# A change to a kernel

A Trainium2 kernel in Tile. Each change is traced through the code before it is run; then its result is given, and at the end why.

## The inputs

From the reference program:

~~~python
D_MODEL = 1024
BATCH = 1
SEQ = 256
DEPTH = 2
RET_HEADS = 4
RET_QK_DIM = 128
RET_V_DIM = 256
RET_CHUNK = 128
SB_HEADS = 8
SB_HEAD_DIM = 128
SB_BLOCK = 128
D_FF = 4 * D_MODEL
ROPE_BASE = 10000.0
NORM_EPS = 1e-6
GN_EPS = 1e-5
RET_QK = RET_HEADS * RET_QK_DIM
RET_V = RET_HEADS * RET_V_DIM
SB_W = SB_HEADS * SB_HEAD_DIM
IN_SIZES = (RET_QK, RET_QK, RET_V, RET_V, SB_W, SB_W, SB_W, D_MODEL, D_MODEL)
D_IN = RET_QK * 2 + RET_V * 2 + SB_W * 3 + D_MODEL * 2
kernel_name = 'hybrid_retention_stickbreaking_gated'
_drawn_inputs = setup_inputs
def setup_inputs(seed: int = 0) -> dict:
    key = jax.random.key(seed)
    ks = jax.random.split(key, 10)
    f32 = jnp.float32
    x = jax.random.normal(ks[0], (BATCH, SEQ, D_MODEL), f32)
    w_in = jax.random.normal(ks[1], (DEPTH, D_MODEL, D_IN), f32) * D_MODEL ** -0.5
    p_ret = jax.random.normal(ks[2], (DEPTH, RET_V, D_MODEL), f32) * RET_V ** -0.5
    p_sb = jax.random.normal(ks[3], (DEPTH, SB_W, D_MODEL), f32) * SB_W ** -0.5
    w_out = jax.random.normal(ks[4], (DEPTH, D_MODEL, D_MODEL), f32) * D_MODEL ** -0.5
    w_up = jax.random.normal(ks[5], (DEPTH, D_MODEL, D_FF), f32) * D_MODEL ** -0.5
    w_down = jax.random.normal(ks[6], (DEPTH, D_FF, D_MODEL), f32) * D_FF ** -0.5
    g_mix = 1.0 + 0.02 * jax.random.normal(ks[7], (DEPTH, D_MODEL), f32)
    g_mlp = 1.0 + 0.02 * jax.random.normal(ks[8], (DEPTH, D_MODEL), f32)
    g_final = 1.0 + 0.02 * jax.random.normal(ks[9], (D_MODEL,), f32)
    return {'x': x, 'w_in': w_in, 'p_ret': p_ret, 'p_sb': p_sb, 'w_out': w_out,
            'w_up': w_up, 'w_down': w_down, 'g_mix': g_mix, 'g_mlp': g_mlp,
            'g_final': g_final}
def setup_inputs(seed=0):
    import zlib
    import numpy as np
    out = dict(_drawn_inputs(seed))
    spreads = {}
    factors = {'g_mix': 2.77, 'g_final': 8.088, 'g_mlp': 2.85}
    for name, (base, spread) in spreads.items():
        noise = np.random.default_rng([zlib.crc32(name.encode()), seed]).standard_normal(out[name].shape)
        drawn = base * np.exp(spread * noise) if base else spread * noise
        out[name] = __import__('jax').numpy.asarray(drawn.astype(out[name].dtype))
    for name, factor in factors.items():
        out[name] = (out[name] * factor).astype(out[name].dtype)
    return out
~~~

## The kernel

This version passes the check below. Lines that stand in the diff are not repeated here, as marked.

~~~python
import math
from contextlib import ExitStack
import numpy as np
import concourse.bass as bass
import concourse.tile as tile
from concourse import mybir
from concourse._compat import with_exitstack
F32 = mybir.dt.float32
F32R = mybir.dt.float32r
BF16 = mybir.dt.bfloat16
AF = mybir.ActivationFunctionType
ALU = mybir.AluOpType
PSUM = bass.MemoryType.PSUM
P = 128
D = 1024
S = 256
DEPTH = 2
KT = D // P
RH = 4
SH = 8
D_FF = 4 * D
NORM_EPS = 1e-6
GN_EPS = 1e-5
NEG = -1e30
OFF = {}
_o = 0
for _n, _w in (("q_r", 512), ("k_r", 512), ("v_r", 1024), ("g_r", 1024), ("q_s", 1024),
               ("k_s", 1024), ("v_s", 1024), ("g_a", 1024), ("g_b", 1024)):
    OFF[_n] = _o
    _o += _w
LOOKAHEAD = 3
WARM = 9
RAW_AHEAD = 2
class WeightStream:
    def __init__(self, nc, pools, units):
        self.nc = nc
        self.raw_pool, self.hi_pool, self.lo_pool = pools
        self.units = units
        self.raw = []
        self.parts = {}
        self.split = 0
        self.pos = 0
    def load(self, pieces=1, between=lambda j: None):
        u = len(self.raw)
        t = self.raw_pool.tile([P, 4, 512], F32, tag="raw", name=f"raw{u}")
        src = self.units[u].rearrange("(k p) n -> p k n", p=P)
        n = 4 // pieces
        for j in range(pieces):
            self.nc.sync.dma_start(out=t[:, j * n:(j + 1) * n, :], in_=src[:, j * n:(j + 1) * n, :])
            between(j)
        self.raw.append(t)
    def _split(self, h):
        src = self.raw[h // 2][:, 2 * (h % 2):2 * (h % 2) + 2, :]
        hi = self.hi_pool.tile([P, 2, 512], F32R, tag="hi", name=f"whi{h}")
        lo = self.lo_pool.tile([P, 2, 512], F32R, tag="lo", name=f"wlo{h}")
        for sl in ((slice(0, 1), slice(1, 2)) if h < 2 else (slice(0, 2),)):
            self.nc.scalar.copy(out=hi[:, sl], in_=src[:, sl])
            self.nc.vector.tensor_tensor(out=lo[:, sl], in0=src[:, sl], in1=hi[:, sl].bitcast(F32),
                                         op=ALU.subtract)
        self.parts[h] = (hi, lo)
    def ahead(self, h):
        while self.split < min(h + 1 + LOOKAHEAD, 2 * len(self.units)):
            while len(self.raw) < min(self.split // 2 + 1 + RAW_AHEAD, len(self.units)):
                self.load()
            self._split(self.split)
            self.split += 1
    def take(self):
        h = self.pos
        self.ahead(h)
        self.pos += 1
        return self.parts.pop(h)
@with_exitstack
def kernel_body(ctx, tc, x, w_in, p_ret, p_sb, w_out, w_up, w_down, g_mix, g_mlp, g_final,
                      c_sq, c_tab, c_decay, out):
    nc = tc.nc
    const = ctx.enter_context(tc.tile_pool(name="const", bufs=1))
    big = ctx.enter_context(tc.tile_pool(name="big", bufs=1))
    raw_pool = ctx.enter_context(tc.tile_pool(name="raw", bufs=3))
    hi_pool = ctx.enter_context(tc.tile_pool(name="hi", bufs=4))
    lo_pool = ctx.enter_context(tc.tile_pool(name="lo", bufs=4))
    wk = ctx.enter_context(tc.tile_pool(name="wk", bufs=2))
    small = ctx.enter_context(tc.tile_pool(name="small", bufs=2))
    psA = ctx.enter_context(tc.tile_pool(name="psA", bufs=4, space=PSUM))
    psB = ctx.enter_context(tc.tile_pool(name="psB", bufs=4, space=PSUM))
    units = []
    def add(w, r0, c0):
        units.append(w[r0:r0 + 512, c0:c0 + 512])
    def add_cols(w, c0, n):
        for c in range(c0, c0 + n, 512):
            add(w, 0, c)
            add(w, 512, c)
    for l in range(DEPTH):
        for n, wd in (("q_s", 1024), ("k_s", 1024), ("v_s", 1024), ("q_r", 512), ("k_r", 512),
                      ("v_r", 1024), ("g_r", 1024), ("g_a", 1024), ("g_b", 1024)):
            add_cols(w_in[l], OFF[n], wd)
        for c in (0, 512):
            for w in (p_sb[l], p_ret[l]):
                add(w, 0, c)
                add(w, 512, c)
        add_cols(w_out[l], 0, D)
        for g in range(4):
            add_cols(w_up[l], g * 1024, 1024)
# ... lines 103 to 109 stand in the diff
    ws = WeightStream(nc, (raw_pool, hi_pool, lo_pool), units)
    tc.keep_in_program_order(nc.scalar.preload_act_table_set("natural_log_exp_and_others"))
    nc.scalar.dma_start(out=gn[0:16, :], in_=g_mix.rearrange("l (k p) -> (l k) p", p=P))
    nc.scalar.dma_start(out=gn[16:32, :], in_=g_mlp.rearrange("l (k p) -> (l k) p", p=P))
# ... lines 114 to 120 stand in the diff
    ws.load(2)
    ws.load()
    cst = const.tile([P, 2, P], F32, name="cst")
    nc.sync.dma_start(out=cst, in_=c_sq[:, 1:3, :])
    tri_f, ones = cst[:, 0, :], cst[:, 1, :]
    tab = const.tile([P, 2, S], F32, name="tab")
    nc.sync.dma_start(out=tab, in_=c_tab)
    dec = const.tile([P, RH + 1, S], F32, name="dec")
    nc.sync.dma_start(out=dec, in_=c_decay)
    warm = wk.tile([P, 512], F32, tag="t2", name="warm").bitcast(BF16)[:, 0:512]
    nc.vector.memset(warm, 0.0)
    wps = psA.tile([P, 512], F32, tag="a", name="wps")
    for _ in range(WARM):
        nc.tensor.matmul(wps, lhsT=warm[:, 0:P], rhs=warm, start=True, stop=True)
    gps = psA.tile([P, 512], F32, tag="a", name="gps")
# ... lines 136 to 152 stand in the diff
        r = small.tile([P, 8], F32, tag="r", name="r")
        nc.gpsimd.tensor_tensor(out=r[:, :n], in0=v[:, :n], in1=half[:, :n], op=ALU.pow)
        return r
    def rstd_rows(r):
        dg = wk.tile([P, 2, S], F32, tag="t1", name="dg")[:, 0, :]
        for t in range(2):
            nc.vector.tensor_scalar(dg[:, t * P:(t + 1) * P], ident, r[:, t:t + 1], None, ALU.mult)
        bc = psB.tile([P, 512], F32, tag="b", name="bc")
        nc.tensor.matmul(bc[:, :S], lhsT=ones, rhs=dg, start=True, stop=True)
# ... lines 162 to 191 stand in the diff
                st = first and kk == 0 and o % 2 == 0
                sp = last and kk == 1
                nc.tensor.matmul(dst, lhsT=whi[:, kk, cols], rhs=ahi, start=st, stop=False,
                                 skip_group_check=True)
                nc.tensor.matmul(dst, lhsT=whi[:, kk, cols], rhs=alo, start=False, stop=False,
                                 skip_group_check=True)
                nc.tensor.matmul(dst, lhsT=wlo[:, kk, cols], rhs=ahi, start=False, stop=sp,
# ... lines 199 to 223 stand in the diff
        t2 = wk.tile([P, 2, S], F32, tag="t2", name="t2")
        nc.vector.tensor_tensor(out=t1, in0=src, in1=cr[:, None, :].to_broadcast([P, 2, S]), op=ALU.mult)
        for a, b in ((0, 64), (64, 0)):
# ... lines 227 to 245 stand in the diff
    trir = const.tile([P, P], F32R, name="trir")
# ... lines 247 to 270 stand in the diff
                rcs = small.tile([P, 2], F32, tag="rcs", name="rcs")
                nc.vector.tensor_scalar(rcs, rc[:, 0:2], P ** -0.5, None, ALU.mult)
                cr = wk.tile([P, S], F32, tag="cr", name="cr", bufs=1)
                sr = wk.tile([P, S], F32, tag="sr", name="sr", bufs=1)
                nc.vector.tensor_tensor(out=cr, in0=tab[:, 0, :], in1=rb, op=ALU.mult)
                nc.vector.tensor_tensor(out=sr, in0=tab[:, 1, :], in1=rb, op=ALU.mult)
# ... lines 277 to 295 stand in the diff
            nc.vector.scalar_tensor_tensor(out=lo, in0=src, scalar=rc[:, t:t + 1], in1=hi.bitcast(F32),
                                           op0=ALU.mult, op1=ALU.subtract)
        banks0 = cols512(half_T, h, norm_tick)
        state["evac"] = lambda: evac_q(0, banks0)
        evac_q(1, cols512(half_T, h, norm_tick))
        rc, rb, rcs = state["rc"], state["rb"], state["rcs"]
# ... lines 302 to 335 stand in the diff
                nc.vector.scalar_tensor_tensor(out=two(dst, w), in0=two(src, w), scalar=rcs[:, t:t + 1],
                                               in1=neg[:, None, 0:w].to_broadcast([P, 2, w]), op0=ALU.mult,
                                               op1=ALU.add)
            e = wk.tile([P, 768], F32, tag="e", name="e")
            nc.scalar.activation(e, z, AF.Abs)
            nc.scalar.activation(e, e, AF.Exp, scale=-1.0)
            nc.scalar.activation(e, e, AF.Ln, bias=1.0)
            nc.vector.scalar_tensor_tensor(out=e, in0=z, scalar=0.0, in1=e, op0=ALU.max, op1=ALU.add)
            sk[i] = (z, parts(e, 768))
        def st1(i):
            z, lp = sk[i]
# ... lines 347 to 379 stand in the diff
                    hd, rem = divmod(i - lag, step)
                    if rem == 0 and 0 <= hd < n:
                        fn(hd)
                yield
        def ticker(gen):
            def tick():
                try:
                    next(gen)
                except StopIteration:
                    pass
            return tick
        tc.keep_in_program_order(nc.scalar.preload_act_table_set("natural_log_exp_and_others"))
# ... lines 392 to 398 stand in the diff
            for i, b in enumerate(banks):
                hd = slice(o + 2 * i, o + 2 * i + 2)
# ... lines 401 to 409 stand in the diff
                nc.scalar.activation(gr[:, t, c * 512:(c + 1) * 512], banks[t], AF.Identity,
                                     scale=rc[:, t:t + 1])
        for _ in sg:
            pass
        for c in range(2):
# ... lines 415 to 421 stand in the diff
            nc.tensor.matmul(sp[:, 0:S], lhsT=qk[:, RH + hd, 0:P], rhs=qk[:, hd, :], start=True, stop=False,
                             skip_group_check=True)
            nc.tensor.matmul(sp[:, S:384], lhsT=qk[:, RH + hd, P:S], rhs=qk[:, hd, P:S], start=False, stop=True,
                             skip_group_check=True)
            sc = wk.tile([P, 768], F32, tag="e", name="sc")[:, 0:384]
            for a, b in ((0, 256), (256, 384)):
                nc.vector.tensor_tensor(out=sc[:, a:b], in0=sp[:, a:b], in1=dec[:, hd, 0:b - a], op=ALU.mult)
            rt[hd] = parts(sc, 384)
        def rt1(hd):
# ... lines 431 to 443 stand in the diff
                nc.vector.bn_stats(out=st[:, t, :], in_=op[:, t * S:(t + 1) * S])
                nc.vector.bn_aggr(out=mv[:, t, :], in_=st[:, t, :])
            r = rstd_col(mv[:, :, 1], 2, GN_EPS, 1.0)
            y = wk.tile([P, 2, S], F32, tag="t2", name="y")
            for t in range(2):
                nc.vector.tensor_scalar(y[:, t, :], op[:, t * S:(t + 1) * S], mv[:, t, 0:1], r[:, t:t + 1],
                                        ALU.subtract, ALU.mult)
            nc.vector.tensor_tensor(out=y, in0=y, in1=gr[:, :, e], op=ALU.mult)
# ... lines 452 to 523 stand in the diff
                bk = banks[t] if c == 0 else psA.tile([P, 512], F32, tag="a", name="bk")
                for k in range(KT):
# ... lines 526 to 536 stand in the diff
                i = 2 + t + c // 256
                nc.scalar.activation(s[:, 0:wd], blk[:, cc], AF.Square, accum_out=ms[:, i:i + 1])
                v = small.tile([P, 1], F32, tag="fv", name="fv")
                nc.vector.tensor_scalar(v, ms[:, i:i + 1], 1.0 / D, ms[:, t:t + 1] if c == 0 else prev,
                                        ALU.mult, ALU.add)
                prev = v
                nc.vector.tensor_tensor(out=xg[t][:, 512 + c:512 + c + wd], in0=blk[:, cc],
# ... lines 544 to 575 stand in the diff
                    nc.vector.scalar_tensor_tensor(
# ... lines 577 to 627 stand in the diff
    sq[:, 0, :] = np.eye(P)
    sq[:, 1, :] = i[:, None] >= i[None, :]
    sq[:, 2, :] = 1.0
    pos = np.arange(S, dtype=np.float32)
    half = P // 2
    inv = (np.float32(10000.0) ** (-np.arange(half, dtype=np.float32) / np.float32(half))).astype(np.float32)
    ang = (pos[None, :] * inv[:, None]).astype(np.float32).astype(np.float64)
    tab = np.zeros((P, 2, S), np.float32)
    tab[:, 0, :] = np.concatenate([np.cos(ang), np.cos(ang)], 0)
    tab[:, 1, :] = np.concatenate([np.sin(ang), -np.sin(ang)], 0)
    dec = np.zeros((P, RH + 1, S), np.float32)
    df = np.arange(S)[None, :] - i[:, None]
    for h in range(RH):
        lg = math.log1p(-2.0 ** (-5 - h))
        dec[:, h, :] = np.where(df >= 0, np.exp(lg * np.maximum(df, 0)) * P ** -0.5, 0.0)
    dec[:, RH, :] = np.where(df > 0, 0.0, NEG)
    return {"sq": sq, "tab": tab, "decay": dec}
_INS = ['x', 'w_in', 'p_ret', 'p_sb', 'w_out', 'w_up', 'w_down', 'g_mix', 'g_mlp', 'g_final']
_OUTS = [((1, 256, 1024), 'float32')]
def kernel(**inputs):
    import concourse.bacc as _bacc
    from concourse.bass_utils import run_bass_kernel_spmd as _run
    nc = _bacc.Bacc("TRN2", target_bir_lowering=False, num_devices=1)
    arrays, args = {}, []
    named = [(n, np.ascontiguousarray(inputs[n])) for n in _INS] + list(_constants().items())
    for name, a in named:
        arrays[f"in_{name}_dram"] = a
        args.append(nc.dram_tensor(f"in_{name}_dram", a.shape, mybir.dt.from_np(a.dtype), kind="ExternalInput").ap())
    for i, (shape, dtype) in enumerate(_OUTS):
        dt = mybir.dt.from_np(np.dtype(dtype))
        args.append(nc.dram_tensor(f"out_{i}_dram", shape, dt, kind="ExternalOutput").ap())
    with tile.TileContext(nc) as tc:
        kernel_body(tc, *args)
    r = _run(nc, [arrays], core_ids=[0])
    return r.results[0]["out_0_dram"]
~~~

## The check

Each version is built for the chip and then run in the instruction-level simulator with its race detector on. The run must end, and the outputs must be finite and agree with the reference within bounds. A version can fail by a data race, a semaphore race, a deadlock, NaN or inf, wrong values, a read of memory that it has not written, or a refusal by the build. The simulator fills memory that was never written with NaN and refuses most reads of bytes that still belong to an earlier tile. Tile gives a tile its slot at its first write; tiles of one tag take their slots in the order in which the code first writes them, while other ready work may be reordered; a deadlock over slots is found when the kernel is built.

## Change 1, to the kernel above

~~~diff
--- before.py
+++ after.py
@@ -103,7 +103,7 @@
             for c in (0, 512):
                 add(w_down[l], g * 1024, c)
                 add(w_down[l], g * 1024 + 512, c)
-    xn = big.tile([P, 2, D], F32, tag="g_r", name="xn")
+    xs = big.tile([P, 2, D], F32, tag="x", name="x")
     xv = x[0].rearrange("(t p) d -> p t d", p=P)
     ident = const.tile([P, P], F32, name="ident")
     gn = const.tile([32, P], F32, name="gn")
@@ -114,7 +114,7 @@
     nc.scalar.dma_start(out=ident, in_=c_sq[:, 0, :])
     def load_x(j):
         c = slice(j * 256, (j + 1) * 256)
-        nc.sync.dma_start(out=xn[:, :, c], in_=xv[:, :, c])
+        nc.sync.dma_start(out=xs[:, :, c], in_=xv[:, :, c])
     load_x(0)
     ws.load(4, lambda j: load_x(j // 2 + 1) if j % 2 == 0 else None)
     load_x(3)
@@ -136,17 +136,26 @@
     nc.tensor.transpose(gps[:, :32], gn, ident[0:32, 0:32])
     gcol = const.tile([P, 32], F32, name="gcol")
     nc.vector.tensor_copy(out=gcol, in_=gps[:, :32])
-    xT = big.tile([P, KT, S], F32, tag="xT", name="xT")
     def split_to(hi, lo, src):
         nc.scalar.copy(out=hi, in_=src)
         nc.vector.tensor_tensor(out=lo, in0=src, in1=hi.bitcast(F32), op=ALU.subtract)
-    def gain_split(hi, lo, k, gi, src=None):
+    def part(a, k, j):
+        return a[k // 2][:, k % 2, j, :]
+    def split_pair(a, k, src):
+        split_to(a[k // 2][:, :, 0, :], a[k // 2][:, :, 1, :], src.rearrange("p (a b) -> p a b", a=2))
+    def gain_split(h, k, gi, src):
         g = gcol[:, gi * 8 + k:gi * 8 + k + 1]
-        src = xT[:, k, :] if src is None else src
-        nc.scalar.activation(hi[:, k, :], src, AF.Identity, scale=g)
-        nc.vector.scalar_tensor_tensor(out=lo[:, k, :], in0=src, scalar=g,
-                                       in1=hi[:, k, :].bitcast(F32), op0=ALU.mult,
+        hi, lo = part(h, k, 0), part(h, k, 1)
+        nc.scalar.activation(hi, src, AF.Identity, scale=g)
+        nc.vector.scalar_tensor_tensor(out=lo, in0=src, scalar=g, in1=hi.bitcast(F32), op0=ALU.mult,
                                        op1=ALU.subtract)
+    def turned(src, f0):
+        tp = psB.tile([P, 512], F32, tag="b", name="tp")
+        for a in range(2):
+            for t in range(2):
+                f = f0 + a * P
+                nc.tensor.transpose(tp[:, a * S + t * P:a * S + (t + 1) * P], src(t)[:, f:f + P], ident)
+        return tp
     def rstd_col(ms, n, eps, scale):
         v = small.tile([P, 8], F32, tag="v", name="v")
         nc.vector.tensor_scalar(v[:, :n], ms, scale, eps, ALU.mult, ALU.add)
@@ -162,30 +171,33 @@
         rb = wk.tile([P, S], F32, tag="rb", name="rb", bufs=1)
         nc.vector.tensor_copy(out=rb, in_=bc[:, :S])
         return rb
-    def square_sum(acc, j):
-        s = wk.tile([P, 512], F32, tag="t2", name="sqs")
-        src = xT[:, 2 * j:2 * j + 2, :].rearrange("p a b -> p (a b)")
-        if j == 0:
-            nc.scalar.activation(acc, src, AF.Square)
-        else:
-            nc.scalar.activation(s, src, AF.Square)
-            nc.vector.tensor_tensor(out=acc, in0=acc, in1=s, op=ALU.add)
-    def col_sums(acc):
-        cs = psB.tile([P, 512], F32, tag="b", name="cs")
-        nc.vector.tensor_tensor(out=acc[:, 0:S], in0=acc[:, 0:S], in1=acc[:, S:512], op=ALU.add)
-        for t in range(2):
-            nc.tensor.matmul(cs[:, 2 * t:2 * t + 2], lhsT=acc[:, t * P:(t + 1) * P], rhs=ones[:, 0:2],
-                             start=(t == 0), stop=(t == 1), skip_group_check=True)
-        return rstd_col(cs[:, 0:4:2], 2, NORM_EPS, 1.0 / D)
-    def at(a, k):
-        return a[k // 2][:, k % 2, :] if isinstance(a, list) else a[:, k, :]
+    class Norm:
+        def __init__(self, gi):
+            self.gi = gi
+            self.ms = small.tile([P, 4], F32, tag="ms4", name="ms4")
+            self.h = paired("h", "h")
+        def squares(self, c):
+            for t in range(2):
+                scr = wk.tile([P, 512], F32, tag="t2", name="scr")
+                nc.scalar.activation(scr, xs[:, t, c * 512:(c + 1) * 512], AF.Square,
+                                     accum_out=self.ms[:, 2 * c + t:2 * c + t + 1])
+        def turn(self, j):
+            tp = turned(lambda t: xs[:, t, :], 2 * j * P)
+            for a in range(2):
+                gain_split(self.h, 2 * j + a, self.gi, tp[:, a * S:(a + 1) * S])
+        def turn_half(self, c):
+            self.turn(2 * c)
+            self.turn(2 * c + 1)
+        def rstd(self):
+            ms0 = small.tile([P, 2], F32, tag="ms0", name="ms0")
+            nc.vector.tensor_tensor(out=ms0, in0=self.ms[:, 0:2], in1=self.ms[:, 2:4], op=ALU.add)
+            return rstd_col(ms0, 2, NORM_EPS, 1.0 / D)
     def flat(a):
         return a.rearrange("p a b -> p (a b)")
-    PASSES = ((0, 0), (0, 1), (1, 0))
     def half_T(banks, k0, act, first, last):
         whi, wlo = ws.take()
         for kk in range(2):
-            ahi, alo = (at(a, k0 + kk) for a in act)
+            ahi, alo = (part(act, k0 + kk, j) for j in range(2))
             for o in range(4):
                 dst = banks[o // 2][:, (o % 2) * S:(o % 2 + 1) * S]
                 cols = slice(o * P, (o + 1) * P)
@@ -199,25 +211,26 @@
                                  skip_group_check=True)
     def half_N(banks, k0, act, first, last):
         whi, wlo = ws.take()
-        ahi, alo = act
-        for kk in range(2):
-            k = k0 + kk
-            for t in range(2):
-                tok = slice(t * P, (t + 1) * P)
-                st = first and kk == 0
-                sp = last and kk == 1
-                nc.tensor.matmul(banks[t], lhsT=ahi[:, k, tok], rhs=whi[:, kk, :], start=st, stop=False)
-                nc.tensor.matmul(banks[t], lhsT=alo[:, k, tok], rhs=whi[:, kk, :], start=False, stop=False)
-                nc.tensor.matmul(banks[t], lhsT=ahi[:, k, tok], rhs=wlo[:, kk, :], start=False, stop=sp)
+        for kk, t in sorted(((kk, t) for kk in range(2) for t in range(2)), key=lambda x: x[last]):
+            ahi, alo = (part(act, k0 + kk, j)[:, t * P:(t + 1) * P] for j in range(2))
+            st = first and kk == 0
+            sp = last and kk == 1
+            nc.tensor.matmul(banks[t], lhsT=ahi, rhs=whi[:, kk, :], start=st, stop=False)
+            nc.tensor.matmul(banks[t], lhsT=alo, rhs=whi[:, kk, :], start=False, stop=False)
+            nc.tensor.matmul(banks[t], lhsT=ahi, rhs=wlo[:, kk, :], start=False, stop=sp)
+    PASSES = ((0, 0), (0, 1), (1, 0))
     def two_banks():
         return [psA.tile([P, 512], F32, tag="a", name="pa") for _ in range(2)]
-    def cols512(fn, act, tick):
+    def cols512(fn, act, tick=None):
         banks = two_banks()
         for i in range(4):
             fn(banks, 2 * i, act, i == 0, i == 3)
+            if later:
+                later.pop(0)()
             if tick is not None:
                 tick()
         return banks
+    later = []
     def rot2(dst, bank, cr, sr):
         src = bank.rearrange("p (h t) -> p h t", h=2)
         t1 = wk.tile([P, 2, S], F32, tag="t1", name="t1")
@@ -227,19 +240,11 @@
             nc.vector.tensor_tensor(out=t2[b:b + 64], in0=src[a:a + 64],
                                     in1=sr[a:a + 64, None, :].to_broadcast([64, 2, S]), op=ALU.mult)
         nc.vector.tensor_tensor(out=dst, in0=t1, in1=t2, op=ALU.add)
-    def hT_tiles():
-        return [big.tile([P, KT, S], F32R, tag=t, name=t) for t in ("hhi", "hlo")]
-    h0 = hT_tiles()
-    tps = []
+    def paired(tag, name):
+        return [big.tile([P, 2, 2, S], F32R, tag=f"{tag}{i}", name=name) for i in range(4)]
+    norm0 = Norm(0)
     for j in range(4):
-        tp = psB.tile([P, 512], F32, tag="b", name="tp")
-        tps.append(tp)
-        for a in range(2):
-            for t in range(2):
-                k = 2 * j + a
-                nc.tensor.transpose(tp[:, a * S + t * P:a * S + (t + 1) * P], xn[:, t, k * P:(k + 1) * P], ident)
-        for a in range(2):
-            gain_split(*h0, 2 * j + a, 0, tp[:, a * S:(a + 1) * S])
+        norm0.turn(j)
         ws.ahead(j - LOOKAHEAD)
     half = const.tile([P, 8], F32, name="half")
     nc.vector.memset(half, -0.5)
@@ -247,24 +252,16 @@
     nc.vector.tensor_copy(out=trir, in_=tri_f)
     onesr = const.tile([P, P], F32R, name="onesr")
     nc.vector.tensor_copy(out=onesr, in_=ones)
-    def first_sums():
-        ms4 = small.tile([P, 4], F32, tag="ms4", name="ms4")
-        ms0 = small.tile([P, 2], F32, tag="ms0", name="ms0")
-        for t in range(2):
-            for c in range(2):
-                scr = wk.tile([P, 512], F32, tag="t2", name="scr")
-                nc.scalar.activation(scr, xn[:, t, c * 512:(c + 1) * 512], AF.Square,
-                                     accum_out=ms4[:, 2 * c + t:2 * c + t + 1])
-        nc.vector.tensor_tensor(out=ms0, in0=ms4[:, 0:2], in1=ms4[:, 2:4], op=ALU.add)
-        for j in range(4):
-            nc.vector.tensor_copy(out=xT[:, 2 * j:2 * j + 2, :].rearrange("p a b -> p (a b)"), in_=tps[j])
-        return rstd_col(ms0, 2, NORM_EPS, 1.0 / D)
-    def mix(l, h, rc_fn):
+    def mix(l, norm):
+        h = norm.h
         state = {"n": 0}
         def norm_tick():
             state["n"] += 1
             if state["n"] == 3:
-                state["rc"] = rc_fn()
+                if l == 0:
+                    norm.squares(0)
+                    norm.squares(1)
+                state["rc"] = norm.rstd()
             if state["n"] == 5:
                 rc = state["rc"]
                 rb = rstd_rows(rc)
@@ -277,19 +274,19 @@
                 state.update(rb=rb, rcs=rcs, cr=cr, sr=sr)
             if state["n"] == 6:
                 state["evac"]()
-        qs = [[big.tile([P, 2, S], F32R, tag=f"q{i}{j}", name="qs") for i in range(4)] for j in range(2)]
-        q1 = big.tile([P, SH, P], F32, tag="q1", name="q1")
-        k0 = big.tile([P, 2, SH, P], F32R, tag="k0", name="k0")
-        k1 = big.tile([P, SH, P], F32, tag="k1", name="k1")
-        v0 = big.tile([P, 2, D], F32R, tag="v0", name="v0")
-        v1 = big.tile([P, D], F32, tag="v1", name="v1")
+        qs = paired("q", "qs")
+        q1 = big.tile([P, SH, P], F32, tag="qb", name="q1")
+        k0 = [big.tile([P, 2, 4, P], F32R, tag=f"k{c}", name="k0") for c in range(2)]
+        k1 = [big.tile([P, 4, P], F32, tag=f"k{2 + c}", name="k1") for c in range(2)]
+        v0 = [big.tile([P, 2, 512], F32R, tag=f"v{c}", name="v0") for c in range(2)]
+        v1 = [big.tile([P, 512], F32, tag=f"v{2 + c}", name="v1") for c in range(2)]
         def evac_q(c, banks):
             for i, b in enumerate(banks):
                 hd = 4 * c + 2 * i
                 u = wk.tile([P, 2, S], F32, tag="t1", name="u")
                 nc.vector.tensor_tensor(out=u, in0=b.rearrange("p (h t) -> p h t", h=2),
                                         in1=state["rb"][:, None, :].to_broadcast([P, 2, S]), op=ALU.mult)
-                split_to(qs[0][2 * c + i], qs[1][2 * c + i], u)
+                split_pair(qs, hd, flat(u))
                 nc.scalar.copy(out=q1[:, hd:hd + 2, :], in_=u[:, :, P:S])
         def put_v(hi, lo, src, t):
             nc.scalar.activation(hi, src, AF.Identity, scale=rc[:, t:t + 1])
@@ -302,34 +299,34 @@
         for c in range(2):
             banks = cols512(half_T, h, None)
             for i, b in enumerate(banks):
-                hd = slice(4 * c + 2 * i, 4 * c + 2 * i + 2)
+                hd = slice(2 * i, 2 * i + 2)
                 bv = b.rearrange("p (h t) -> p h t", h=2)
-                split_to(k0[:, 0, hd, :], k0[:, 1, hd, :], bv[:, :, 0:P])
-                nc.scalar.copy(out=k1[:, hd, :], in_=bv[:, :, P:S])
+                split_to(k0[c][:, 0, hd, :], k0[c][:, 1, hd, :], bv[:, :, 0:P])
+                nc.scalar.copy(out=k1[c][:, hd, :], in_=bv[:, :, P:S])
         for c in range(2):
             banks = cols512(half_N, h, None)
-            cols = slice(c * 512, (c + 1) * 512)
-            put_v(v0[:, 0, cols], v0[:, 1, cols], banks[0], 0)
-            nc.scalar.activation(v1[:, cols], banks[1], AF.Identity, scale=rc[:, 1:2])
+            put_v(v0[c][:, 0, :], v0[c][:, 1, :], banks[0], 0)
+            nc.scalar.activation(v1[c], banks[1], AF.Identity, scale=rc[:, 1:2])
         neg = dec[:, RH, :]
         sk = {}
-        sb = [[None] * 4, [None] * 4]
+        sb = [None] * 4
         def parts(src, n):
-            hi = wk.tile([P, 768], F32R, tag="phi", name="phi", bufs=1)[:, 0:n]
-            lo = wk.tile([P, 768], F32R, tag="plo", name="plo", bufs=1)[:, 0:n]
-            split_to(hi, lo, src)
-            return hi, lo
+            a = wk.tile([P, 2, 768], F32R, tag="parts", name="parts", bufs=1)[:, :, 0:n]
+            split_to(a[:, 0, :], a[:, 1, :], src)
+            return a
         def two(a, w):
             return a.rearrange("p (h t) -> p h t", t=w)
         def st0(i):
             z0 = psB.tile([P, 512], F32, tag="b", name="z0")
             z1 = psB.tile([P, 512], F32, tag="b", name="z1")
+            c, r = divmod(2 * i, 4)
             for j in range(2):
                 for n, (a, b) in enumerate(PASSES):
-                    nc.tensor.matmul(z0[:, j * S:(j + 1) * S], lhsT=k0[:, a, 2 * i + j, :], rhs=qs[b][i][:, j, :],
-                                     start=(n == 0 and j == 0), stop=(n == 2 and j == 1), skip_group_check=True)
+                    nc.tensor.matmul(z0[:, j * S:(j + 1) * S], lhsT=k0[c][:, a, r + j, :],
+                                     rhs=part(qs, 2 * i + j, b), start=(n == 0 and j == 0),
+                                     stop=(n == 2 and j == 1), skip_group_check=True)
             for j in range(2):
-                nc.tensor.matmul(z1[:, j * P:(j + 1) * P], lhsT=k1[:, 2 * i + j, :], rhs=q1[:, 2 * i + j, :],
+                nc.tensor.matmul(z1[:, j * P:(j + 1) * P], lhsT=k1[c][:, r + j, :], rhs=q1[:, 2 * i + j, :],
                                  start=(j == 0), stop=(j == 1), skip_group_check=True)
             z = wk.tile([P, 768], F32, tag="z", name="z")
             for dst, src, w, t in ((z[:, 0:512], z0, S, 0), (z[:, 512:768], z1[:, 0:S], P, 1)):
@@ -347,33 +344,32 @@
             c0 = psB.tile([P, 512], F32, tag="b", name="c0")
             c1 = psB.tile([P, 512], F32, tag="b", name="c1")
             for n in range(2):
-                nc.tensor.matmul(c0, lhsT=trir, rhs=lp[n][:, 0:512], start=(n == 0), stop=False,
+                nc.tensor.matmul(c0, lhsT=trir, rhs=lp[:, n, 0:512], start=(n == 0), stop=False,
                                  skip_group_check=True)
-                nc.tensor.matmul(c1[:, 0:S], lhsT=trir, rhs=lp[n][:, 512:768], start=(n == 0), stop=(n == 1))
-                nc.tensor.matmul(two(c0, S)[:, :, P:S], lhsT=onesr, rhs=two(lp[n][:, 512:768], P), start=False,
+                nc.tensor.matmul(c1[:, 0:S], lhsT=trir, rhs=lp[:, n, 512:768], start=(n == 0), stop=(n == 1))
+                nc.tensor.matmul(two(c0, S)[:, :, P:S], lhsT=onesr, rhs=two(lp[:, n, 512:768], P), start=False,
                                  stop=(n == 1), skip_group_check=True)
             w = wk.tile([P, 768], F32, tag="e", name="w")
             nc.vector.tensor_tensor(out=w[:, 0:512], in0=z[:, 0:512], in1=c0, op=ALU.subtract)
             nc.vector.tensor_tensor(out=w[:, 512:768], in0=z[:, 512:768], in1=c1[:, 0:S], op=ALU.subtract)
             nc.scalar.activation(w, w, AF.Exp)
-            whi = wk.tile([P, 512], F32R, tag="whi", name="whi", bufs=1)
-            wlo = wk.tile([P, 512], F32R, tag="wlo", name="wlo", bufs=1)
-            split_to(whi, wlo, w[:, 0:512])
-            sk[i] = (whi, wlo, w)
+            wp = wk.tile([P, 2, 2, S], F32R, tag="wp", name="wp", bufs=1)
+            split_pair([wp], 0, w[:, 0:512])
+            sk[i] = (wp, w)
         def st2(i):
-            w = sk.pop(i)
+            wp, w = sk.pop(i)
             op = psB.tile([P, 512], F32, tag="b", name="op")
+            c, r = divmod(2 * i, 4)
             for j in range(2):
-                e = slice((2 * i + j) * P, (2 * i + j + 1) * P)
+                e = slice((r + j) * P, (r + j + 1) * P)
                 o = j * S
                 for n, (a, b) in enumerate(PASSES):
-                    nc.tensor.matmul(op[:, o:o + S], lhsT=v0[:, a, e], rhs=w[b][:, o:o + S],
+                    nc.tensor.matmul(op[:, o:o + S], lhsT=v0[c][:, a, e], rhs=wp[:, j, b, :],
                                      start=(n == 0 and j == 0), stop=False, skip_group_check=True)
-                nc.tensor.matmul(op[:, o + P:o + S], lhsT=v1[:, e], rhs=w[2][:, 512 + j * P:512 + (j + 1) * P],
+                nc.tensor.matmul(op[:, o + P:o + S], lhsT=v1[c][:, e], rhs=w[:, 512 + j * P:512 + (j + 1) * P],
                                  start=False, stop=(j == 1), skip_group_check=True)
-            for j in range(2):
-                sb[j][i] = big.tile([P, 2, S], F32R, tag=f"q{i}{j}", name="sb")
-            split_to(flat(sb[0][i]), flat(sb[1][i]), op)
+            sb[i] = big.tile([P, 2, 2, S], F32R, tag=f"q{i}", name="sb")
+            split_pair(sb, 2 * i, op)
         def staged(n, step, stages):
             for i in range((n - 1) * step + stages[-1][1] + 1):
                 for fn, lag in reversed(stages):
@@ -392,7 +388,7 @@
         sg = staged(SH // 2, 4, ((st0, 0), (st1, 6), (st2, 9)))
         tick = ticker(sg)
         qk = big.tile([P, 2 * RH, S], F32, tag="qk", name="qk")
-        vr = [big.tile([P, 2, D], F32R, tag=f"vr{j}", name="vr") for j in range(2)]
+        vr = [big.tile([P, 2, 2, S], F32R, tag=f"vr{j}", name="vr") for j in range(RH)]
         gr = big.tile([P, 2, D], F32, tag="g_r", name="gr")
         for o in (0, RH):
             banks = cols512(half_T, h, tick)
@@ -401,9 +397,9 @@
                 rot2(qk[:, hd, :], b, state["cr"], state["sr"])
         for c in range(2):
             banks = cols512(half_N, h, tick)
-            cols = slice(c * 512, (c + 1) * 512)
-            for t in range(2):
-                put_v(vr[0][:, t, cols], vr[1][:, t, cols], banks[t], t)
+            for t in range(2):
+                for j in range(2):
+                    put_v(vr[2 * c + j][:, t, 0, :], vr[2 * c + j][:, t, 1, :], banks[t][:, j * S:(j + 1) * S], t)
         for c in range(2):
             banks = cols512(half_N, h, tick)
             for t in range(2):
@@ -415,7 +411,7 @@
             for t in range(2):
                 blk = gr[:, t, c * 512:(c + 1) * 512]
                 nc.scalar.activation(blk, blk, AF.Silu)
-        rp = [big.tile([P, KT, S], F32R, tag=f"k{j}", name="rp") for j in range(2)]
+        rp = paired("k", "rp")
         rt = {}
         def rt0(hd):
             sp = psB.tile([P, 512], F32, tag="b", name="scp")
@@ -431,13 +427,11 @@
             sc = rt[hd]
             e = slice(hd * S, (hd + 1) * S)
             op = psB.tile([P, 512], F32, tag="b", name="rop")
+            ends = ((0, P, 0, 0), (P, S, S, 0), (S, 384, S, 1))
             for n, (i, j) in enumerate(PASSES):
-                nc.tensor.matmul(op[:, 0:S], lhsT=sc[i][:, 0:P], rhs=vr[j][:, 0, e], start=(n == 0), stop=False,
-                                 skip_group_check=True)
-                nc.tensor.matmul(op[:, S:512], lhsT=sc[i][:, P:S], rhs=vr[j][:, 0, e], start=False, stop=False,
-                                 skip_group_check=True)
-                nc.tensor.matmul(op[:, S:512], lhsT=sc[i][:, S:384], rhs=vr[j][:, 1, e], start=False,
-                                 stop=(n == 2), skip_group_check=True)
+                for a, b, o, t in ends:
+                    nc.tensor.matmul(op[:, o:o + S], lhsT=sc[:, i, a:b], rhs=vr[hd][:, t, j, :],
+                                     start=(n == 0 and a == 0), stop=(n == 2 and t == 1), skip_group_check=True)
             mv = small.tile([P, 2, 2], F32, tag="mv", name="mv")
             st = small.tile([P, 2, 6], F32, tag="st", name="st")
             for t in range(2):
@@ -452,72 +446,59 @@
             rt[hd] = y
         def rt2(hd):
             y = rt.pop(hd)
-            tp = psB.tile([P, 512], F32, tag="b", name="rtp")
-            for a in range(2):
-                for t in range(2):
-                    nc.tensor.transpose(tp[:, a * S + t * P:a * S + (t + 1) * P], y[:, t, a * P:(a + 1) * P], ident)
-            dst = slice(2 * hd, 2 * hd + 2)
-            split_to(flat(rp[0][:, dst, :]), flat(rp[1][:, dst, :]), tp)
+            tp = turned(lambda t: y[:, t, :], 0)
+            split_pair(rp, 2 * hd, tp)
         rg = staged(RH, 3, ((rt0, 0), (rt1, 1), (rt2, 4)))
         tick = ticker(rg)
-        sig = [big.tile([P, KT, S], F32, tag=f"v{i}", name=f"sig{i}") for i in range(2)]
+        sig = [[big.tile([P, 2, 512], F32, tag=f"v{2 * c + t}", name="sig") for t in range(2)] for c in range(2)]
         for i in range(2):
             for c in range(2):
-                banks = cols512(half_T, h, tick)
-                for j, b in enumerate(banks):
-                    k = 4 * c + 2 * j
-                    tmp = wk.tile([P, 2, S], F32, tag="t1", name="gt")
-                    nc.vector.tensor_tensor(out=tmp, in0=b.rearrange("p (h t) -> p h t", h=2),
-                                            in1=rb[:, None, :].to_broadcast([P, 2, S]), op=ALU.mult)
-                    nc.scalar.activation(sig[i][:, k:k + 2, :], tmp, AF.Sigmoid)
+                banks = cols512(half_N, h, tick)
+                for t in range(2):
+                    nc.scalar.activation(sig[c][t][:, i, :], banks[t], AF.Sigmoid, scale=rc[:, t:t + 1])
         for _ in rg:
             pass
-        mhi, mlo = [big.tile([P, KT, S], F32R, tag=f"vr{j}", name="mp") for j in range(2)]
+        mp = paired("vr", "mp")
+        def turn_merged(c, j):
+            split_pair(mp, 4 * c + 2 * j, turned(lambda t: sig[c][t][:, 0, :], 2 * j * P))
         for c in range(2):
-            pb = cols512(half_T, sb, None)
-            for j, b in enumerate(pb):
-                k = 4 * c + 2 * j
-                dst = sig[1][:, k:k + 2, :].rearrange("p a b -> p (a b)")
-                nc.vector.tensor_tensor(out=dst, in0=b, in1=dst, op=ALU.mult)
-            pa = cols512(half_T, rp, None)
-            for j, b in enumerate(pa):
-                k = 4 * c + 2 * j
-                sa = sig[0][:, k:k + 2, :].rearrange("p a b -> p (a b)")
-                sg2 = flat(sig[1][:, k:k + 2, :])
-                nc.vector.tensor_tensor(out=sa, in0=b, in1=sa, op=ALU.mult)
-                nc.vector.tensor_tensor(out=sa, in0=sa, in1=sg2, op=ALU.add)
-                split_to(mhi[:, k:k + 2, :].rearrange("p a b -> p (a b)"),
-                         mlo[:, k:k + 2, :].rearrange("p a b -> p (a b)"), sa)
-        acc = big.tile([P, 512], F32, tag="qk", name="acc")
-        h2 = hT_tiles()
+            pb = cols512(half_N, sb)
+            for t in range(2):
+                nc.vector.tensor_tensor(out=sig[c][t][:, 1, :], in0=pb[t], in1=sig[c][t][:, 1, :], op=ALU.mult)
+            pa = cols512(half_N, rp)
+            for t in range(2):
+                m, gb = (sig[c][t][:, i, :] for i in range(2))
+                nc.vector.tensor_tensor(out=m, in0=pa[t], in1=m, op=ALU.mult)
+                nc.vector.tensor_tensor(out=m, in0=m, in1=gb, op=ALU.add)
+            later.append(lambda c=c: [turn_merged(c, j) for j in range(2)])
+        return residual(mp, Norm(DEPTH + l), last=True)
+    def residual(act, norm, last):
         for c in range(2):
-            banks = cols512(half_T, (mhi, mlo), None)
-            for j, b in enumerate(banks):
-                k = 4 * c + 2 * j
-                dst = xT[:, k:k + 2, :].rearrange("p a b -> p (a b)")
-                nc.vector.tensor_tensor(out=dst, in0=b, in1=dst, op=ALU.add)
-                gain_split(*h2, k, DEPTH + l)
-                gain_split(*h2, k + 1, DEPTH + l)
-                square_sum(acc, k // 2)
-        return h2, acc
-    def last_cols(act, xr):
-        gfin = big.tile([P, D], F32, tag="xT", name="gfin")
+            banks = cols512(half_N, act)
+            for t in range(2):
+                dst = xs[:, t, c * 512:(c + 1) * 512]
+                nc.vector.tensor_tensor(out=dst, in0=banks[t], in1=dst, op=ALU.add)
+            if last:
+                norm.squares(c)
+                later.append(lambda c=c: norm.turn_half(c))
+        return norm
+    def last_cols(act):
+        gfin = big.tile([P, D], F32, tag="g_r", name="gfin")
         nc.scalar.dma_start(out=gfin, in_=g_final.partition_broadcast(P))
         ws_parts = [ws.take() for _ in range(4)]
-        ahi, alo = act
         banks = two_banks()
         ms = small.tile([P, 5], F32, tag="msf", name="msf")
         lo, hi = slice(0, 512), slice(512, D)
         xg = [None, None]
         for t in range(2):
             s = wk.tile([P, 512], F32, tag="t1", name="fs")
-            nc.scalar.activation(s, xr[:, t, lo], AF.Square, accum_out=ms[:, t:t + 1])
+            nc.scalar.activation(s, xs[:, t, lo], AF.Square, accum_out=ms[:, t:t + 1])
             nc.vector.tensor_scalar(ms[:, t:t + 1], ms[:, t:t + 1], 1.0 / D, NORM_EPS, ALU.mult, ALU.add)
-            xg[t] = big.tile([P, D], F32, tag=("v0", "v1")[t], name="xg")
-            nc.vector.tensor_tensor(out=xg[t][:, lo], in0=xr[:, t, lo], in1=gfin[:, lo], op=ALU.mult)
+            xg[t] = big.tile([P, D], F32, tag=f"v{t}", name="xg")
+            nc.vector.tensor_tensor(out=xg[t][:, lo], in0=xs[:, t, lo], in1=gfin[:, lo], op=ALU.mult)
         for t in range(2):
             tok = slice(t * P, (t + 1) * P)
-            blk = xr[:, t, hi]
+            blk = xs[:, t, hi]
             wd = 512 // (t + 1)
             for c in range(0, 512, wd):
                 cc = slice(c, c + wd)
@@ -526,11 +507,12 @@
                     whi, wlo = ws_parts[k // 2]
                     kk = k % 2
                     dst = bk[:, cc]
-                    nc.tensor.matmul(dst, lhsT=ahi[:, k, tok], rhs=whi[:, kk, cc], start=(k == 0),
+                    ahi, alo = part(act, k, 0)[:, tok], part(act, k, 1)[:, tok]
+                    nc.tensor.matmul(dst, lhsT=ahi, rhs=whi[:, kk, cc], start=(k == 0),
                                      stop=False, skip_group_check=True)
-                    nc.tensor.matmul(dst, lhsT=alo[:, k, tok], rhs=whi[:, kk, cc], start=False, stop=False,
+                    nc.tensor.matmul(dst, lhsT=alo, rhs=whi[:, kk, cc], start=False, stop=False,
                                      skip_group_check=True)
-                    nc.tensor.matmul(dst, lhsT=ahi[:, k, tok], rhs=wlo[:, kk, cc], start=False,
+                    nc.tensor.matmul(dst, lhsT=ahi, rhs=wlo[:, kk, cc], start=False,
                                      stop=(k == KT - 1), skip_group_check=True)
                 nc.vector.tensor_tensor(out=blk[:, cc], in0=bk[:, cc], in1=blk[:, cc], op=ALU.add)
                 s = wk.tile([P, 512], F32, tag="t1", name="fs")
@@ -544,32 +526,29 @@
                                         in1=gfin[:, 512 + c:512 + c + wd], op=ALU.mult)
             r = small.tile([P, 8], F32, tag="r", name="r")
             nc.gpsimd.tensor_tensor(out=r[:, 0:1], in0=v, in1=half[:, 0:1], op=ALU.pow)
-            ob = big.tile([P, D], F32, tag=("hhi", "hlo")[t], name="ob")
+            ob = big.tile([P, D], F32, tag=f"h{t}", name="ob")
             nc.scalar.activation(ob[:, 0:384], xg[t][:, 0:384], AF.Identity, scale=r[:, 0:1])
             nc.vector.tensor_scalar(ob[:, 384:512], xg[t][:, 384:512], r[:, 0:1], None, ALU.mult)
             nc.scalar.dma_start(out=out[0, tok, lo], in_=ob[:, lo])
             nc.vector.tensor_scalar(ob[:, hi], xg[t][:, hi], r[:, 0:1], None, ALU.mult)
             nc.sync.dma_start(out=out[0, tok, hi], in_=ob[:, hi])
-    UPTAGS = (("k0", "k1"), ("v0", "v1"), ("vr0", "vr1"), ("k0", "k1"))
-    def mlp(l, h, acc):
+    UPTAGS = ("k", "v", "vr", "k")
+    def mlp(l, norm):
         final = l == DEPTH - 1
+        h = norm.h
+        nnorm = None
         state = {"n": 0}
         def tick():
             state["n"] += 1
             if state["n"] == 3:
-                state["rc"] = col_sums(acc)
+                state["rc"] = norm.rstd()
             if state["n"] == 5:
                 state["rb"] = rstd_rows(state["rc"])
             if state["n"] == 6:
                 state["evac"]()
-        nacc = nh = None
-        if not final:
-            nacc = big.tile([P, 512], F32, tag="qk", name="nacc")
-        xr = None
         for g in range(4):
-            uhi = big.tile([P, KT, S], F32R, tag=UPTAGS[g][0], name="uhi")
-            ulo = big.tile([P, KT, S], F32R, tag=UPTAGS[g][1], name="ulo")
-            def evac_up(c, banks, uhi=uhi, ulo=ulo):
+            up = paired(UPTAGS[g], "up")
+            def evac_up(c, banks, up=up):
                 for j, b in enumerate(banks):
                     k = 4 * c + 2 * j
                     u = wk.tile([P, 512], F32, tag="t1", name="u")
@@ -577,51 +556,27 @@
                         out=u.rearrange("p (h t) -> p h t", h=2), in0=b.rearrange("p (h t) -> p h t", h=2),
                         scalar=0.0, in1=state["rb"][:, None, :].to_broadcast([P, 2, S]), op0=ALU.max, op1=ALU.mult)
                     nc.scalar.activation(u, u, AF.Square)
-                    split_to(uhi[:, k:k + 2, :].rearrange("p a b -> p (a b)"),
-                             ulo[:, k:k + 2, :].rearrange("p a b -> p (a b)"), u)
+                    split_pair(up, k, u)
             banks0 = cols512(half_T, h, tick if g == 0 else None)
             if g == 0:
                 state["evac"] = lambda b=banks0: evac_up(0, b)
             else:
                 evac_up(0, banks0)
             evac_up(1, cols512(half_T, h, tick if g == 0 else None))
-            if final and g == 0:
-                xr = big.tile([P, 2, D], F32, tag="g_r", name="xr")
+            if final and g == 3:
+                banks = cols512(half_N, up)
                 for t in range(2):
-                    for c in range(2):
-                        tp = psB.tile([P, 512], F32, tag="b", name="xtp")
-                        for a in range(4):
-                            nc.tensor.transpose(tp[:, a * P:(a + 1) * P], xT[:, 4 * c + a, t * P:(t + 1) * P], ident)
-                        nc.scalar.copy(out=xr[:, t, c * 512:(c + 1) * 512], in_=tp)
-            if not final:
-                for c in range(2):
-                    banks = cols512(half_T, (uhi, ulo), None)
-                    for j, b in enumerate(banks):
-                        k = 4 * c + 2 * j
-                        dst = xT[:, k:k + 2, :].rearrange("p a b -> p (a b)")
-                        nc.vector.tensor_tensor(out=dst, in0=b, in1=dst, op=ALU.add)
-                        if g == 3:
-                            if nh is None:
-                                nh = hT_tiles()
-                            gain_split(*nh, k, l + 1)
-                            gain_split(*nh, k + 1, l + 1)
-                            square_sum(nacc, k // 2)
+                    dst = xs[:, t, 0:512]
+                    nc.vector.tensor_tensor(out=dst, in0=banks[t], in1=dst, op=ALU.add)
+                last_cols(up)
             else:
-                for c in range(2):
-                    if g == 3 and c == 1:
-                        last_cols((uhi, ulo), xr)
-                        continue
-                    banks = cols512(half_N, (uhi, ulo), None)
-                    for t in range(2):
-                        dst = xr[:, t, c * 512:(c + 1) * 512]
-                        nc.vector.tensor_tensor(out=dst, in0=banks[t], in1=dst, op=ALU.add)
-        return nh, nacc
-    rc_fn = first_sums
-    h = h0
+                if g == 3:
+                    nnorm = Norm(l + 1)
+                residual(up, nnorm, last=g == 3)
+        return nnorm
+    norm = norm0
     for l in range(DEPTH):
-        h, acc = mix(l, h, rc_fn)
-        h, nacc = mlp(l, h, acc)
-        rc_fn = (lambda a: (lambda: col_sums(a)))(nacc)
+        norm = mlp(l, mix(l, norm))
 def _constants():
     i = np.arange(P)
     sq = np.zeros((P, 3, P), np.float32)
~~~

### Trace

1. Hunks in order.
- Input: `xn` (tag `g_r`) becomes `xs` (tag `x`, [P,2,D] F32), which stays resident. `load_x` targets `xs`.
- Helpers: `xT` goes. `part`, `split_pair`, `turned` (psB) and a new `gain_split` arrive.
- `Norm` replaces `square_sum`, `col_sums` and `first_sums`. It uses `ms4`, `ms0` and four `h{i}` tiles.
- `half_T`/`half_N` read through `part`. `half_N` orders its loop by `x[last]`. `cols512` pops `later`.
- `paired` tiles are [P,2,2,S] F32R. q, k, v, vr, sb, rp, mp and up change shape and tags.
- `parts` and `wp` merge hi and lo. st0, st1, st2, rt1 and rt2 are reindexed.
- Gates and merge become token-major (`sig[c][t]`, tags `v0`..`v3`), with `rc` as sigmoid scale.
- `residual`, `last_cols` and `mlp` work on `xs`.

2. `part(a, k, j)` is `a[k // 2][:, k % 2, j, :]`. For k=0 it is tile 0, row 0. For k=5 it is tile 2, row 1. For k=7 it is tile 3, row 1. `split_pair(a, k, src)` writes `[:, :, 0, :]` and `[:, :, 1, :]`, both [P,2,S], from a 512-column source viewed as (2,256). Every call passes an even k (hd, 4*c+2*j, 2*hd, 2*i, 0), so reader and writer agree. ScalarE and VectorE may read PSUM sources and write SBUF, and each VectorE subtract has one PSUM input at most.

3. First norm. `turn(j)` transposes features 2jP to 2jP+255 of both token blocks, filling tp columns a*256+t*128. For j=3, features 768 to 1023 give k=6,7. This matches `gcol[:, gi*8+k]`. `norm0 = Norm(0)` follows `paired`, so the name exists. All `load_x` pieces write `xs` first. For l=0, squares come at tick 3, before `norm.rstd()`. They write ms columns 0,1 (c=0) and 2,3 (c=1); adding `0:2` and `2:4` gives per-token sums over 1024 features. No column is unwritten.

4. Does deferred work reach its reader in time? In the merge, c=0 appends `turn_merged(0)`. The next `cols512` (pb, c=1) pops it after i=0, writing mp[0] and mp[1]. c=1 appends the second, and `residual` starts `cols512(half_N, act)`: i=0 reads k=0,1 from mp[0], then the pop writes mp[2], mp[3]. i=1 reads mp[1], i=2 reads mp[2]. Each write precedes its read in code. `turn_half(0)` is popped in residual c=1, after `xs` columns 0:512 were updated. `turn_half(1)` is popped after i=0 of the next mlp or mix, when only h[0] has been read; h[2] is read at i=2. `xs` next changes in a later residual. With `last=False` nothing is queued, and final g=3 goes to `last_cols` with an empty list. Defaults `c=c` bind the loop value.

5. Do `h` tiles overlap old readers? `Norm(DEPTH + l)` is built after the gate matmuls, and `Norm(l + 1)` at g=3 after both `half_T` passes. First writes come later still, so old `h` readers all precede them.

6. Attention indices. For i=3, `divmod(6, 4)` gives c=1, r=2, so j=0,1 reads local heads 2,3 of k0[1], stored with `hd = slice(2*i, 2*i+2)`. qs is tile 3, row j. v0[1] columns (2+j)*128 match heads 6,7. `wp[:, j, b, :]` holds w columns j*256 onward, the same bytes as the old `w[b][:, o:o+S]`. sb[i] takes tag q{i}; the readers of qs[i] are in st0(i), before st2(i). q1 has its own tag `qb`, so no cross-wait arises.

7. Retention. Bank t column j*256 of block c is head 2c+j, stored in vr[2c+j] as (t, part). In rt1, trips per pass are (0:128→0:256, t=0), (128:256→256:512, t=0), (256:384→256:512, t=1). Only the first trip of n=0 has start. By the Trainium skill's PSUM page `first_mm` clears bits of the whole bank, so the later columns overwrite first and then accumulate. Columns 256:512 therefore get both key blocks. This is the old arithmetic, and `e` still selects `gr`.

8. Slots of tag `r` (bufs=2). `rc` is one `r` tile and is now read by the sigmoids: `scale=rc[:, t:t + 1]`. These are interleaved with rt1, each of which takes an `r`. `staged(RH, 3, ...)` runs rt1 at generator trips 1, 4, 7, 10. The first gate block covers trips 0–3, the second 4–7. So rt1(0) takes the other slot, and rt1(1), at trip 4, needs the slot of `rc` while three blocks of sigmoids (6 reads) are still to come in code order. Is that a cycle?

9. Follow what those sigmoids need. They need `banks` from psA, freed by the activations into `gr` and by earlier sigmoids; `h`, complete; hi, lo and raw weight tiles, freed by earlier gate matmuls and splits; and tags v0..v3, whose old readers are in the drained `sg`. rt0, rt1 and rt2 use psB, wk `e`, `parts`, `t2`, small tiles and `k` tiles. No gate instruction needs an rt result or comes behind an rt tile of its own tag. The gates can be placed ahead of rt1(1)'s GpSimd pow; then `rc` is released and rt1(1) proceeds. The wait costs overlap but is acyclic, given that ready work may be reordered.

10. The same kind of inversion can be traced in `parts` (bufs=1): st0(1) at trip 4 writes the tile before st1(0) at trip 6 has read the first one. The first needs only st1(0), which needs c0, c1 (psB) and w (tag `e`, third use, freed when e(0) is split). It resolves by reordering as well. Merging hi and lo adds no holder: both halves were read at the same points.

11. Gates and merge. Units order g_a, g_b, each c=0 then c=1, matches `for i`, `for c`. Token-major banks put tokens on partitions, and `rc[:, t]` is the token's factor, so sigmoid(scale*x) is right. i=0 multiplies p_ret output, i=1 p_sb output, as before; unit order per c is sb then ret. mp overwrites vr only after `rg` is drained.

12. `half_N` with last true sorts by t: (0,0),(1,0),(0,1),(1,1). Start occurs only for first and kk=0, stop at kk=1 on the final wlo. Each bank is one group of 512 columns, so the clear hits no other sum.

13. MLP tags: g=0 `k` after rp was read, g=1 `v` after sig was last read by `turn_merged(1)`, popped in w_out's first block, g=2 `vr` after mp, g=3 `k` after g=0's residual. `last_cols` reads `up` in `k`, writes xg in v0, v1, gfin in g_r, ob in h0, h1; each old reader is earlier. Takes: 4 for c=0 and 4 in `last_cols`, matching the 4 down units.

14. Space: xs 8 KiB replaces xT 8; h 16, q 16, qb 4, k 16, v 16, vr 16, qk 8, g_r 8 equal the old sums. No growth.

15. Weighing: no fault was found. The riskiest new access is `scale=rc[:, t:t + 1]` against the two `r` slots; it closes because `banks = cols512(half_N, h, tick)` takes nothing from rt1. What remains is whether the scheduler handles that long inversion. The forecast is a pass.

Verdict before the run: it passes the check (chance of passing: 82 in 100).

### Result

The version passed the check. It also gave the right result on a Trainium2 chip.

## Why change 1 passed

A near version deadlocked:

~~~text
DeadlockException: Deadlock detected!
Tile qs_195 (needed by I-415, InstTensorCopy from kernel.py::140) is waiting for a slot of tag 'q1' of pool 'big' (bufs=1); all of that tag's slots are held by q1_198.
Tile sig_1647 (needed by I-1763, InstActivation from kernel.py::458) is waiting for a slot of tag 'v0' of pool 'big' (bufs=1); all of that tag's slots are held by v0_203.
Tile sig_1648 (needed by I-1764, InstActivation from kernel.py::458) is waiting for a slot of tag 'v1' of pool 'big' (bufs=1); all of that tag's slots are held by v0_204.
[cut]
~~~

From that version to this one:

~~~diff
--- before.py
+++ after.py
@@ -276,5 +276,5 @@
                 state["evac"]()
         qs = paired("q", "qs")
-        q1 = big.tile([P, SH, P], F32, tag="q1", name="q1")
+        q1 = big.tile([P, SH, P], F32, tag="qb", name="q1")
         k0 = [big.tile([P, 2, 4, P], F32R, tag=f"k{c}", name="k0") for c in range(2)]
         k1 = [big.tile([P, 4, P], F32, tag=f"k{2 + c}", name="k1") for c in range(2)]
~~~

`paired("q", "qs")` forms its tags with `tag=f"{tag}{i}"`, so `qs` occupies `q0`, `q1`, `q2` and `q3` of pool `big`, which has `bufs=1`. The separate tile `q1` is live at the same time. `tag="qb"` keeps it out of the slot of `qs[1]`.

In the near version that line says `tag="q1"`. In `evac_q`, trip i=0 splits into `qs[0]` and then writes `q1[:, 0:2, :]`, which takes the one `q1` slot. Trip i=1 splits into `qs[1]`, and it is this first write that the message names: `qs_195`, needed by I-415, waits for tag `q1`, held by `q1_198`. Its `InstTensorCopy` fits `nc.scalar.copy` in `split_to`.

The holder is read until `st0(3)`. `st0(1)` reads `qs[1]` in its first write of `z0`, and `z1`, whose matmuls read the holder, takes its slot of the same tag `b` after `z0`, so the release needs the very write that is waiting. The waits of `sig_1647` and `sig_1648` for `v0` and `v1` are likely downstream.

Before change 1 the tag `"q1"` was safe, because `qs` used the tags `q{i}{j}`, `q00` to `q31`. The deciding rule, that tiles of one tag share its `bufs` slots, is stated by the message ("all of that tag's slots are held"). The near version was refused while being built, so it never reached a chip.

The trace in hindsight. The forecast was right. Step 6 decided it: "q1 has its own tag `qb`, so no cross-wait arises". It closed this in a clause, without noting that `paired` itself makes a tag `q1`.

Step 8 is false: rt1(1) "needs the slot of `rc`". Tag `r` has two slots, and the one of rt1(0) is free once its two `tensor_scalar` calls for `y` have read `r`, so `rc` can stay. Step 9 inherits this with "then `rc` is released and rt1(1) proceeds". Step 15 then ranked that access as the riskiest, above the tag.

The build settles the doubts about slot order in steps 8 to 10; the chip run settles the result on the chip. Steps 9 and 10 leaned on free reordering.

To carry over. When a change generates tags from a prefix and an index, expand every generated tag and compare it with each literal tag of that pool, above all where `bufs=1` and both tiles are live together.
